# Software pipelining of the delta-rule scan across token blocks, with raised priority for the scan and deferred token scaling in the output projection

A Trainium2 kernel in Tile, reviewed for correctness before it was run.

## The reference

~~~python
import jax, jax.numpy as jnp
from jax import lax
import numpy as np
D_MODEL = 1024
BATCH = 1
SEQ = 2048
DEPTH = 1
N_META = 16
CHUNK = 64
N_PAD = CHUNK - N_META
DN_HEADS = 4
DN_DK = 128
DN_DV = 128
CONV_K = 4
GLA_HEADS = 4
GLA_DK = 64
GLA_DV = 128
GLA_RANK = 16
GLA_NORMALIZER = 16.0
D_FF = 4 * D_MODEL
EPS = 1e-6
DN_QK = DN_HEADS * DN_DK
DN_V = DN_HEADS * DN_DV
GLA_QK = GLA_HEADS * GLA_DK
GLA_V = GLA_HEADS * GLA_DV
MIX_WIDTH = DN_V + GLA_V
SPLITS = (DN_QK, DN_QK, DN_V, DN_V, DN_HEADS, DN_HEADS, GLA_QK, GLA_QK, GLA_V, GLA_V, GLA_RANK)
IN_WIDTH = DN_QK * 2 + DN_V * 2 + DN_HEADS * 2 + GLA_QK * 2 + GLA_V * 2 + GLA_RANK
kernel_name = "hymba_gdn_gla_hybrid"
def rmsnorm(x, g):
    xf = x.astype(jnp.float32)
    y = xf * lax.rsqrt(jnp.mean(xf * xf, axis=-1, keepdims=True) + EPS)
    return (y * g.astype(jnp.float32)).astype(x.dtype)
def l2norm(x):
    xf = x.astype(jnp.float32)
    return xf * lax.rsqrt(jnp.sum(xf * xf, axis=-1, keepdims=True) + EPS)
def causal_conv(x, w):
    K = w.shape[0]
    T = x.shape[1]
    xp = jnp.pad(x, ((0, 0), (K - 1, 0), (0, 0)))
    y = xp[:, 0:T] * w[0]
    for i in range(1, K):
        y = y + xp[:, i:i + T] * w[i]
    return y
def to_head_chunks(x, n_heads):
    B, T, W = x.shape
    return x.reshape(B, T // CHUNK, CHUNK, n_heads, W // n_heads).transpose(0, 3, 1, 2, 4)
def scalar_chunks(x):
    B, T, H = x.shape
    return x.reshape(B, T // CHUNK, CHUNK, H).transpose(0, 3, 1, 2)
def from_head_chunks(o):
    B, H, N, C, d = o.shape
    return o.transpose(0, 2, 3, 1, 4).reshape(B, N * C, H, d)
def gated_delta_chunked(q, k, v, beta, g):
    B, H, N, C, dk = q.shape
    dv = v.shape[-1]
    q = q * (dk ** -0.5)
    gc = jnp.cumsum(g, axis=-1)
    tril = jnp.tril(jnp.ones((C, C), dtype=bool))
    strict = jnp.tril(jnp.ones((C, C), dtype=bool), -1)
    decay = jnp.exp(jnp.where(tril, gc[..., :, None] - gc[..., None, :], -jnp.inf))
    kb = k * beta[..., None]
    a = jnp.einsum('bhncd,bhnsd->bhncs', kb, k) * decay
    m = jnp.eye(C, dtype=jnp.float32) + jnp.where(strict, a, 0.0)
    rhs = jnp.concatenate([v * beta[..., None], kb * jnp.exp(gc)[..., None]], axis=-1)
    sol = lax.linalg.triangular_solve(m, rhs, left_side=True, lower=True, unit_diagonal=True)
    u = sol[..., :dv]
    w = sol[..., dv:]
    attn = jnp.einsum('bhncd,bhnsd->bhncs', q, k) * decay
    qg = q * jnp.exp(gc)[..., None]
    kd = k * jnp.exp(gc[..., -1:] - gc)[..., None]
    glast = jnp.exp(gc[..., -1])
    def step(S, xs):
        u_c, w_c, attn_c, qg_c, kd_c, gl_c = xs
        v_new = u_c - jnp.einsum('bhcd,bhde->bhce', w_c, S)
        o = jnp.einsum('bhcd,bhde->bhce', qg_c, S) + jnp.einsum('bhcs,bhse->bhce', attn_c, v_new)
        S = S * gl_c[..., None, None] + jnp.einsum('bhcd,bhce->bhde', kd_c, v_new)
        return S, o
    xs = (jnp.moveaxis(u, 2, 0), jnp.moveaxis(w, 2, 0), jnp.moveaxis(attn, 2, 0),
          jnp.moveaxis(qg, 2, 0), jnp.moveaxis(kd, 2, 0), jnp.moveaxis(glast, 2, 0))
    S0 = jnp.zeros((B, H, dk, dv), jnp.float32)
    _, o = lax.scan(step, S0, xs)
    return jnp.moveaxis(o, 0, 2)
def gla_chunked(q, k, v, g):
    B, H, N, C, dk = q.shape
    dv = v.shape[-1]
    q = q * (dk ** -0.5)
    b = jnp.cumsum(g, axis=-2)
    bref = b[..., C // 2:C // 2 + 1, :]
    qi = q * jnp.exp(b - bref)
    ki = k * jnp.exp(bref - b)
    tril = jnp.tril(jnp.ones((C, C), dtype=bool))
    A = jnp.where(tril, jnp.einsum('bhncd,bhnsd->bhncs', qi, ki), 0.0)
    o_intra = jnp.einsum('bhncs,bhnse->bhnce', A, v)
    qg = q * jnp.exp(b)
    kd = k * jnp.exp(b[..., -1:, :] - b)
    glast = jnp.exp(b[..., -1, :])
    def step(S, xs):
        qg_c, kd_c, v_c, gl_c = xs
        o = jnp.einsum('bhcd,bhde->bhce', qg_c, S)
        S = S * gl_c[..., None] + jnp.einsum('bhcd,bhce->bhde', kd_c, v_c)
        return S, o
    xs = (jnp.moveaxis(qg, 2, 0), jnp.moveaxis(kd, 2, 0), jnp.moveaxis(v, 2, 0), jnp.moveaxis(glast, 2, 0))
    S0 = jnp.zeros((B, H, dk, dv), jnp.float32)
    _, o_inter = lax.scan(step, S0, xs)
    return o_intra + jnp.moveaxis(o_inter, 0, 2)
def hybrid_layer(x, valid, norm1_g, w_in, conv_w, a_log, dt_bias, dn_norm_g,
                 gla_w2, gla_b, gla_norm_g, w_out, norm2_g, w_up, w_down):
    B, T, _ = x.shape
    vmask = valid[None, :, None]
    h = jnp.where(vmask, rmsnorm(x, norm1_g), 0).astype(x.dtype)
    proj = h @ w_in
    offs = [0]
    for s in SPLITS:
        offs.append(offs[-1] + s)
    (dq, dk_, dv, dz, db, da, gq, gk, gv, gr, glr) = [proj[..., offs[i]:offs[i + 1]] for i in range(len(SPLITS))]
    qkv = jax.nn.silu(causal_conv(jnp.concatenate([dq, dk_, dv], axis=-1), conv_w))
    q_dn = l2norm(to_head_chunks(qkv[..., :DN_QK], DN_HEADS))
    k_dn = l2norm(to_head_chunks(qkv[..., DN_QK:2 * DN_QK], DN_HEADS))
    v_dn = to_head_chunks(qkv[..., 2 * DN_QK:], DN_HEADS).astype(jnp.float32)
    beta = jax.nn.sigmoid(db.astype(jnp.float32))
    g_dn = -jnp.exp(a_log.astype(jnp.float32)) * jax.nn.softplus(da.astype(jnp.float32) + dt_bias.astype(jnp.float32))
    g_dn = jnp.where(vmask, g_dn, 0.0)
    o_dn = from_head_chunks(gated_delta_chunked(q_dn, k_dn, v_dn, scalar_chunks(beta), scalar_chunks(g_dn)))
    o_dn = rmsnorm(o_dn, dn_norm_g) * jax.nn.silu(dz.reshape(B, T, DN_HEADS, DN_DV).astype(jnp.float32))
    o_dn = o_dn.reshape(B, T, DN_V)
    g_gla = jax.nn.log_sigmoid((glr @ gla_w2 + gla_b).astype(jnp.float32)) / GLA_NORMALIZER
    g_gla = jnp.where(vmask, g_gla, 0.0)
    o_gla = gla_chunked(to_head_chunks(gq, GLA_HEADS).astype(jnp.float32),
                        to_head_chunks(gk, GLA_HEADS).astype(jnp.float32),
                        to_head_chunks(gv, GLA_HEADS).astype(jnp.float32),
                        to_head_chunks(g_gla, GLA_HEADS))
    o_gla = rmsnorm(from_head_chunks(o_gla), gla_norm_g) * jax.nn.silu(gr.reshape(B, T, GLA_HEADS, GLA_DV).astype(jnp.float32))
    o_gla = o_gla.reshape(B, T, GLA_V)
    mix = jnp.concatenate([o_dn, o_gla], axis=-1).astype(x.dtype)
    x = x + mix @ w_out
    h2 = rmsnorm(x, norm2_g)
    x = x + jnp.square(jax.nn.relu(h2 @ w_up)) @ w_down
    return x
def setup_inputs(seed: int = 0) -> dict:
    key = jax.random.key(seed)
    ks = jax.random.split(key, 20)
    f32 = jnp.float32
    x = jax.random.normal(ks[0], (BATCH, SEQ, D_MODEL), f32)
    meta_tokens = jax.random.normal(ks[1], (N_META, D_MODEL), f32)
    norm1_g = 1.0 + 0.02 * jax.random.normal(ks[2], (DEPTH, D_MODEL), f32)
    w_in = jax.random.normal(ks[3], (DEPTH, D_MODEL, IN_WIDTH), f32) * D_MODEL ** -0.5
    conv_w = jax.random.normal(ks[4], (DEPTH, CONV_K, 2 * DN_QK + DN_V), f32) * CONV_K ** -0.5
    a_log = jnp.log(jax.random.uniform(ks[5], (DEPTH, DN_HEADS), f32, 1.0, 16.0))
    dt = jnp.exp(jax.random.uniform(ks[6], (DEPTH, DN_HEADS), f32, math_log(0.001), math_log(0.1)))
    dt_bias = dt + jnp.log(-jnp.expm1(-dt))
    dn_norm_g = 1.0 + 0.02 * jax.random.normal(ks[7], (DEPTH, DN_DV), f32)
    gla_w2 = jax.random.normal(ks[8], (DEPTH, GLA_RANK, GLA_QK), f32) * GLA_RANK ** -0.5
    gla_b = 0.01 * jax.random.normal(ks[9], (DEPTH, GLA_QK), f32)
    gla_norm_g = 1.0 + 0.02 * jax.random.normal(ks[10], (DEPTH, GLA_DV), f32)
    w_out = jax.random.normal(ks[11], (DEPTH, MIX_WIDTH, D_MODEL), f32) * MIX_WIDTH ** -0.5
    norm2_g = 1.0 + 0.02 * jax.random.normal(ks[12], (DEPTH, D_MODEL), f32)
    w_up = jax.random.normal(ks[13], (DEPTH, D_MODEL, D_FF), f32) * D_MODEL ** -0.5
    w_down = jax.random.normal(ks[14], (DEPTH, D_FF, D_MODEL), f32) * D_FF ** -0.5
    final_norm_g = 1.0 + 0.02 * jax.random.normal(ks[15], (D_MODEL,), f32)
    return {"x": x, "meta_tokens": meta_tokens, "norm1_g": norm1_g, "w_in": w_in, "conv_w": conv_w,
            "a_log": a_log, "dt_bias": dt_bias, "dn_norm_g": dn_norm_g, "gla_w2": gla_w2, "gla_b": gla_b,
            "gla_norm_g": gla_norm_g, "w_out": w_out, "norm2_g": norm2_g, "w_up": w_up, "w_down": w_down,
            "final_norm_g": final_norm_g}
def math_log(v):
    return float(np.log(v))
def reference(x, meta_tokens, norm1_g, w_in, conv_w, a_log, dt_bias, dn_norm_g, gla_w2, gla_b,
              gla_norm_g, w_out, norm2_g, w_up, w_down, final_norm_g):
    B = x.shape[0]
    pad = jnp.zeros((B, N_PAD, D_MODEL), x.dtype)
    meta = jnp.broadcast_to(meta_tokens.astype(x.dtype)[None], (B, N_META, D_MODEL))
    h = jnp.concatenate([pad, meta, x], axis=1)
    T = h.shape[1]
    valid = jnp.arange(T) >= N_PAD
    for l in range(DEPTH):
        h = hybrid_layer(h, valid, norm1_g[l], w_in[l], conv_w[l], a_log[l], dt_bias[l], dn_norm_g[l],
                         gla_w2[l], gla_b[l], gla_norm_g[l], w_out[l], norm2_g[l], w_up[l], w_down[l])
    return rmsnorm(h, final_norm_g)[:, CHUNK:]
_drawn_inputs = setup_inputs
def setup_inputs(seed=0):
    import zlib
    import numpy as np
    out = dict(_drawn_inputs(seed))
    spreads = {}
    factors = {'dn_norm_g': 7.003,
     'gla_b': 8.0,
     'gla_norm_g': 6.291,
     'norm2_g': 3.431,
     'final_norm_g': 2.85}
    for name, (base, spread) in spreads.items():
        noise = np.random.default_rng([zlib.crc32(name.encode()), seed]).standard_normal(out[name].shape)
        drawn = base * np.exp(spread * noise) if base else spread * noise
        out[name] = __import__('jax').numpy.asarray(drawn.astype(out[name].dtype))
    for name, factor in factors.items():
        out[name] = (out[name] * factor).astype(out[name].dtype)
    return out
~~~

## The kernel before

This version passed the check below.

Parts that the change does not touch are left out, as marked.

~~~python
from contextlib import ExitStack
import numpy as np
import concourse.bass as bass
import concourse.tile as tile
from concourse import mybir
from concourse._compat import with_exitstack
F32 = mybir.dt.float32
F32R = mybir.dt.float32r
I32 = mybir.dt.int32
AF = mybir.ActivationFunctionType
ALU = mybir.AluOpType
PSUM = bass.MemoryType.PSUM
DRAM = bass.MemoryType.DRAM
D = 1024
SEQ = 2048
NMETA = 16
EPS = 1e-6
TB = 512
NB = SEQ // TB
C = 128
NCH = SEQ // C
NK = D // 128
NTOK = 390
NEG = -1.0e30
HP = 300
SH = 2.0**-24
# ... lines 27 to 34 left out
def hybrid_kernel(ctx: ExitStack, tc: tile.TileContext, I: dict, out: bass.AP):
    nc = tc.nc
    V, A, G, T = nc.vector, nc.scalar, nc.gpsimd, nc.tensor
    cp = ctx.enter_context(tc.tile_pool(name="const", bufs=1))
    dp = ctx.enter_context(tc.tile_pool(name="scratch", bufs=1, space=DRAM))
    mmp = ctx.enter_context(tc.tile_pool(name="mmp", bufs=4, space=PSUM))
    wp = ctx.enter_context(tc.tile_pool(name="wts", bufs=2))
    wstack = ctx.enter_context(ExitStack())
    wk = wstack.enter_context(tc.tile_pool(name="work", bufs=2))
    def const(name, shape, src=None, dt=F32):
        t = cp.tile(shape, dt, name=name)
# ... lines 46 to 51 left out
    def mm(name):
        return mmp.tile([128, 512], F32, name=name, tag="mm")
    def h4(t):
        return t.rearrange("p (h c) -> p h c", h=4)
    def t512(name):
        return wk.tile([128, 512], F32, name=name, tag="t512", bufs=4)
    def k4(name, q=wk):
        return q.tile([128, D], F32, name=name, tag="k4", bufs=4)
    def av(name, dt=F32, q=wk):
        return q.tile([128, TB + 4], dt, name=name, tag="av", bufs=8)
    def act(name, q=wk):
        hi = q.tile([128, TB], F32R, name=f"{name}h", tag="ah", bufs=8)
        lo = q.tile([128, TB], F32R, name=f"{name}l", tag="al", bufs=8)
        return hi, lo
    def rsqrt(pool, name, ss, p, n, scale, eps, r=None):
        u = pool.tile([128, n], F32, name=f"{name}_u", tag=f"rsu{n}")
        V.tensor_scalar(out=u[:p], in0=ss, scalar1=scale, scalar2=eps, op0=ALU.mult, op1=ALU.add)
        if r is None:
            r = pool.tile([128, n], F32, name=f"{name}_r", tag=f"rsr{n}")
# ... lines 71 to 74 left out
    def wchunk(src, n, q=wp, eng=V):
        raw = wp.tile([128, 2, 512], F32, name="wraw", tag="wr", bufs=3)
        nc.sync.dma_start(out=raw[:, :, 0:n], in_=src)
        hi = q.tile([128, 2, 512], F32R, name="whi", tag="wh")
        lo = q.tile([128, 2, 512], F32R, name="wlo", tag="wl")
# ... lines 80 to 84 left out
        return raw, hi, lo
    def split(src, hi, lo, scale=None):
        if scale is None:
            A.copy(out=hi, in_=src)
# ... lines 89 to 97 left out
    qkv_d = [dp.tile([128, 12, TB], F32, name=f"qkv_d{b}") for b in range(NB)]
    gv_d = [dp.tile([4, 128, 512], F32, name=f"gv_d{b}") for b in range(NB)]
    gate_d = [dp.tile([4, 128, 1024], F32, name=f"gate_d{b}") for b in range(NB)]
    gla_d = [dp.tile([128, 6, TB], F32, name=f"gla_d{b}") for b in range(NB)]
    gcr_d = [dp.tile([16, 128], F32, name=f"gcr_d{b}") for b in range(NB)]
    gcm_d = dp.tile([4, NMETA], F32, name="gcm_d")
    mix_d = [dp.tile([128, 8, TB], F32, name=f"mix_d{b}") for b in range(NB)]
    xs_d = [dp.tile([128, NK, TB], F32, name=f"xs_d{b}") for b in range(NB)]
    rb_d = [dp.tile([128, TB], F32, name=f"rb_d{b}") for b in range(NB)]
    sq_d = [dp.tile([128, 16, TB], F32, name=f"sq_d{i}") for i in range(7)]
    scan = ctx.enter_context(ExitStack())
    bps = scan.enter_context(tc.tile_pool(name="bps", bufs=4, space=PSUM))
    bp = scan.enter_context(tc.tile_pool(name="scan", bufs=1, side="right"))
    def ps(name):
        return bps.tile([128, 512], F32, name=name, tag="ps")
    tri = bp.tile([128, 128], F32, name="tri")
    madd = bp.tile([128, 128], F32, name="madd")
    mint = bp.tile([128, 128], I32, name="mint")
    beta = [bp.tile([128, 4, 4], F32, name=f"beta{b}") for b in range(NB)]
    gct = [bp.tile([128, 4, 4], F32, name=f"gct{b}") for b in range(NB)]
    beta_m = bp.tile([NMETA, 1, 4], F32, name="beta_m")
    gct_m = bp.tile([NMETA, 1, 4], F32, name="gct_m")
    S = bp.tile([128, 4, 128], F32, name="S")
    Sg = bp.tile([128, 4, 128], F32, name="Sg")
    G.memset(Sg, 0.0)
    kqv_m = bp.tile([128, 12, NMETA], F32, name="kqv_m")
    gla_m = bp.tile([128, 4, NMETA], F32, name="gla_m")
    gv_m = bp.tile([128, 4, 128], F32, name="gv_m", tag="gate", bufs=2)[0:NMETA].rearrange("p h c -> p (h c)")
    def phase_a(b, kc, late=None):
        convw, tails, g1, ealog, dtb, w2, gb, rmask = kc
        meta = b == 0
        def log1p(e, p, shape, tag):
            q = t512("l1p") if shape == [512] else wk.tile([128] + shape, F32, name="l1p", tag=tag)
# ... lines 131 to 143 left out
        rt = wk.tile([128, 4], F32, name="rt", tag="rt")
        rb = wk.tile([128, 512], F32, name="rb", tag="rb", bufs=1)
        if meta:
            hm = wk.tile([128, NK, 32], F32, name="hm", tag="hm", bufs=1)
# ... lines 148 to 152 left out
            eq = wk.tile([128, 2, NMETA], F32, name="eq", tag="eq", bufs=1)
        def stats():
            if late is not None:
                late(0)
            ss = wk.tile([128, 4], F32, name="ss", tag="ss")
# ... lines 158 to 164 left out
            for t in range(4):
                dg = wk.tile([128, 128], F32, name="dg", tag="dg")
# ... lines 167 to 169 left out
            if meta:
# ... lines 171 to 174 left out
                ssm = wk.tile([128, 1], F32, name="ssm", tag="ssm", bufs=1)
# ... lines 176 to 183 left out
        stages = []
        def step(between):
            for job in list(stages):
                if between or not job[1]:
# ... lines 188 to 236 left out
        def scalars(sm, p, nt, bt, gc, gcr):
            w = [128, nt, 4]
            def tl(name):
                return wk.tile(w, F32, name=name, tag="sm4", bufs=8)
# ... lines 241 to 259 left out
            row = wk.tile([16, 128], F32, name="gcrow", tag="gcrow", bufs=1)
# ... lines 261 to 284 left out
        sm = wk.tile([128, 4, 24], F32, name="sm", tag="sm", bufs=1)
# ... lines 286 to 323 left out
        def conv_group(i):
            def meta_c(pm):
# ... lines 326 to 329 left out
                y = wk.tile([128, 4, NMETA], F32, name="ym", tag="ym", bufs=1)
                z = wk.tile([128, 4, NMETA], F32, name="zm", tag="zm", bufs=1)
# ... lines 332 to 364 left out
        if meta:
            smm = wk.tile([128, 1, 24], F32, name="smm", tag="smm", bufs=1)
            raw_m = wk.tile([128, 12, NMETA + 3], F32, name="raw_m", tag="raw_m", bufs=1)
# ... lines 368 to 381 left out
    def b2k(name, tag, bufs, dt=F32):
        return bp.tile([128, 4, 128], dt, name=name, tag=tag, bufs=bufs)
    ATs = [bp.tile([128, 4, 128], F32, name=f"AT{i}") for i in range(1)]
# ... lines 385 to 394 left out
    def dn_pre(c):
# ... lines 396 to 398 left out
        if c is not None:
            b, t = divmod(c, 4)
            kqv = bp.tile([128, 12, 128], F32, name="kqv", tag="kqv", bufs=2)
# ... lines 402 to 411 left out
        ss = bp.tile([128, 8], F32, name="ss8", tag="ss8", bufs=2)
# ... lines 413 to 425 left out
        nkh = bp.tile([128, 4], F32, name="nkh", tag="nkh", bufs=5)
        V.tensor_scalar(out=nkh[:p], in0=ss[:p, 0:4], scalar1=0.5, scalar2=2 * EPS, op0=ALU.mult, op1=ALU.add)
        V.tensor_tensor(out=nkh[:p], in0=nkh[:p], in1=rk[:p, 0:4], op=ALU.mult)
        brk2 = bp.tile([128, 4], F32, name="brk2", tag="brk2", bufs=5)
        V.tensor_tensor(out=brk2[:p], in0=rk[:p, 0:4], in1=rk[:p, 0:4], op=ALU.mult)
        V.tensor_tensor(out=brk2[:p], in0=brk2[:p], in1=bt[:p], op=ALU.mult)
        nbrk2 = bp.tile([128, 4], F32, name="nbrk2", tag="nbrk2", bufs=2)
        V.tensor_scalar(out=nbrk2[:p], in0=brk2[:p], scalar1=-1.0, scalar2=None, op0=ALU.mult)
        if c is not None:
            rq = bp.tile([128, 4], F32, name="rq", tag="rq", bufs=5)
            V.tensor_scalar(out=rq, in0=rk[:, 4:8], scalar1=float(128**-0.5), scalar2=None, op0=ALU.mult)
            r["rq"] = rq
        ngc = bp.tile([128, 4], F32, name="ngc", tag="ngc", bufs=2)
        V.tensor_scalar(out=ngc[:p], in0=gc[:p], scalar1=-1.0, scalar2=None, op0=ALU.mult)
        egd = bp.tile([128, 4], F32, name="egd", tag="egd", bufs=2)
# ... lines 441 to 453 left out
        U = b2k("U", "U", 4)
# ... lines 455 to 467 left out
    def dn_inverse(rs):
# ... lines 469 to 471 left out
        L = 4 * nq * len(rs)
        name = "m" if meta else str(rs[0]["c"])
        d1 = dp.tile([L, w, w], F32, name=f"inv_u{name}")
        d2 = dp.tile([L, w, w], F32, name=f"inv_v{name}")
# ... lines 476 to 480 left out
        v = bp.tile([64, 1024], F32, name="inv_v", tag="inv_v", bufs=1)
        tm = bp.tile([64, 256], F32, name="inv_t", tag="inv_t", bufs=1)
# ... lines 483 to 502 left out
    def dn_levels(rs):
        for r in rs:
            U = vt = r["U"]
# ... lines 506 to 538 left out
    def post(po, scale, gate, mix):
        sq = b2k("sq", "tmp", 6)
        ms = bp.tile([128, 4], F32, name="ms", tag="ms", bufs=2)
# ... lines 542 to 547 left out
        if scale is not None:
            V.tensor_tensor(out=f, in0=f, in1=scale, op=ALU.mult)
        for h in range(4):
            V.scalar_tensor_tensor(
                out=mix[:, h, :], in0=h4(po)[:, h, :], scalar=f[:, h : h + 1], in1=gate[:, h, :], op0=ALU.mult, op1=ALU.mult
            )
    def dn_rec(r, gate, mix, first):
# ... lines 555 to 557 left out
        if c is not None:
            b, t = divmod(c, 4)
            kqv = bp.tile([128, 12, 128], F32, name="kqv", tag="kqv", bufs=2)
# ... lines 561 to 569 left out
        A.activation(out=egc[:, :, 0:p], in_=gcb[:, :, 0:p], func=AF.Exp)
        if c is not None:
            kg = b2k("kg", "tmp", 6)
            qg = b2k("qg", "tmp", 6)
# ... lines 574 to 583 left out
        V.tensor_tensor(out=vs[:p], in0=h4(py)[:p], in1=bc4(brk2[:p], 128, p), op=ALU.mult)
        if c is not None:
            po = ps("po")
            for h in range(4):
# ... lines 588 to 594 left out
        else:
            for h in range(4):
                V.scalar_tensor_tensor(
                    out=S[:, h, :], in0=S[:, h, :], scalar=egc[:, h, p - 1 : p], in1=h4(pu)[:, h, :], op0=ALU.mult, op1=ALU.add
                )
        if c is not None:
            post(po, r["rq"], gate, mix)
    NRM = 1.0 / 16.0
    def gla_meta():
        n = NMETA
        kd = bp.tile([128, 2, 192], F32, name="kd", tag="kd", bufs=1)
        bv = gla_m[:, 2:4, :]
        V.tensor_tensor(out=kd[:, :, 0:n], in0=bv[:, :, n - 1 : n].broadcast_to([128, 2, n]), in1=bv, op=ALU.subtract)
        A.activation(out=kd[:, :, 0:n], in_=kd[:, :, 0:n], func=AF.Exp, scale=NRM)
        V.tensor_tensor(out=kd[:, :, 0:n], in0=kd[:, :, 0:n], in1=gla_m[:, 0:2, :], op=ALU.mult)
        pt = ps("pkd")
        for j in range(2):
            T.transpose(pt[:n, j * 128 : (j + 1) * 128], kd[:, j, 0:n], ident)
        kdt = bp.tile([128, 2, 128], F32, name="gkdt", tag="gkdt", bufs=1)
        A.copy(out=kdt[:n], in_=pt[:n, 0:256].rearrange("p (a b) -> p a b", a=2))
        pu = ps("pgu")
        for h in range(4):
# ... lines 617 to 627 left out
    def gla(c, gate, mix):
        b, t = divmod(c, 4)
        gl = bp.tile([128, 6, 128], F32, name="gl", tag="gl", bufs=1)
        nc.sync.dma_start(out=gl, in_=gla_d[b][:, :, t * 128 : (t + 1) * 128])
        gv = bp.tile([128, 512], F32, name="gv", tag="gv", bufs=1)
# ... lines 633 to 635 left out
        def t1k(name):
            return bp.tile([128, 2, 128], F32, name=name, tag="g1k", bufs=3)
# ... lines 638 to 641 left out
        qi = bp.tile([128, 2, 128], F32, name="qi", tag="qi", bufs=1)
        ki = bp.tile([128, 2, 128], F32, name="ki", tag="ki", bufs=1)
        A.activation(out=qi, in_=dq, func=AF.Exp, scale=NRM)
        A.activation(out=ki, in_=dq, func=AF.Exp, scale=-NRM)
        V.tensor_tensor(out=qi, in0=qi, in1=gl[:, 0:2, :], op=ALU.mult)
        V.tensor_tensor(out=ki, in0=ki, in1=gl[:, 2:4, :], op=ALU.mult)
        eb = t1k("eb")
        A.activation(out=eb, in_=bv, func=AF.Exp, scale=NRM)
        dl = t1k("dl")
        V.tensor_tensor(out=c64(dl), in0=b4[:, :, :, 63:64].broadcast_to([128, 2, 2, 64]), in1=b4, op=ALU.subtract)
        A.activation(out=dl, in_=dl, func=AF.Exp, scale=NRM)
        qg = bp.tile([128, 2, 192], F32, name="gqg", tag="gqg", bufs=1)
        kd = bp.tile([128, 2, 192], F32, name="kd", tag="kd", bufs=1)
# ... lines 655 to 657 left out
        ga = bp.tile([128, 2], F32, name="gall", tag="gall", bufs=2)
# ... lines 659 to 685 left out
        kdt = bp.tile([128, 2, 128], F32, name="gkdt", tag="gkdt", bufs=1)
        A.copy(out=kdt, in_=pt[:, 0:256].rearrange("p (a b) -> p a b", a=2))
        po = ps("pog")
        for h in range(4):
# ... lines 690 to 713 left out
    def scan_meta():
        r = dn_pre(None)
        dn_inverse([r])
        dn_rec(r, None, None, True)
        gla_meta()
    late_mix = []
    def flush_mix(keep=0):
        while len(late_mix) > keep:
            c, i, mix = late_mix.pop(0)
            b, t = divmod(c, 4)
            pm = ps("pmix")
            for h in range(4):
                T.transpose(h4(pm)[:, h, :], mix[:, h, :], ident)
            mt = b2k("mixt", "tmp", 6)
            A.copy(out=mt, in_=h4(pm))
            nc.sync.dma_start(out=mix_d[b][:, 4 * i : 4 * i + 4, t * 128 : (t + 1) * 128], in_=mt)
    def scan_block(b):
        rs = [dn_pre(4 * b + t) for t in range(4)]
        flush_mix()
        dn_inverse(rs)
        for t, r in enumerate(rs):
            c = r["c"]
            for i in (1, 0):
                gate = b2k("gate", "gate", 2)
                nc.sync.dma_start(out=gate.rearrange("p h c -> p (h c)"), in_=gate_d[b][t][:, i * 512 : (i + 1) * 512])
                mix = b2k("mix", "mix", 2)
                if i == 0:
                    dn_levels([r])
                    dn_rec(r, gate, mix, False)
                else:
                    gla(c, gate, mix)
                flush_mix()
                late_mix.append((c, i, mix))
        if b == NB - 1:
            flush_mix()
    def token_scale(terms, bank, dgt, rsp, n=512):
        nt = n // 128
        pf = [bank("pf") for _ in range(nt if len(terms) > 1 else 1)]
        u = rsp("n3_u")
        for x in terms:
            for t in range(nt):
                o = pf[0][:, t : t + 1] if len(terms) == 1 else pf[t][:, 0:1]
                T.matmul(o, lhsT=x[:, t * 128 : (t + 1) * 128], rhs=ones[:, 0:1], start=x is terms[0], stop=x is terms[-1])
        f = rsp("n3_r")
        w = nt // len(pf)
        for t, p in enumerate(pf):
            V.tensor_scalar(
# ... lines 761 to 764 left out
        for t in range(nt):
# ... lines 766 to 768 left out
            else:
                A.activation(out=dg, in_=ident, func=AF.Copy, scale=f[:, t : t + 1])
            T.matmul(pb[:, t * 128 : (t + 1) * 128], lhsT=ones, rhs=dg, start=True, stop=True)
        return pb[:, 0:n]
    def square_sum(tot, x, first, tmp, eng=G):
        if first:
            A.activation(out=tot, in_=x, func=AF.Square)
            return
        sq = tmp("sqk")[:, 0 : x.shape[-1]]
        A.activation(out=sq, in_=x, func=AF.Square)
        eng.tensor_tensor(out=tot, in0=tot, in1=sq, op=ALU.add)
    def tail_part(kc):
        g2, fg, gain = kc
        ev = ctx.enter_context(tc.tile_pool(name="ev", bufs=1, reuse_waits="tile"))
        def e512(name, tag, bufs, dt=F32):
            return ev.tile([128, TB], dt, name=name, tag=tag, bufs=bufs)
        small = [
            lambda name: ev.tile([128, 128], F32, name=name, tag="dge", bufs=1),
            lambda name: ev.tile([128, 4], F32, name=name, tag=name, bufs=2),
        ]
        sqt = lambda name: e512(name, "sq", 2)
        def raws():
            s = ctx.enter_context(ExitStack())
            pool = s.enter_context(tc.tile_pool(name="raw", bufs=1, reuse_waits="tile"))
            return s, [[pool.tile([128, TB], F32, name=n, tag=n, bufs=4) for _ in range(4)] for n in ("b11", "b12", "b22", "b21")]
        raw_s, x7 = raws()
        b11, b12, b22, b21 = x7
        def wo_block(b, x):
            mx = []
            for k in range(NK):
                m = e512("mixk", "wh" if k % 2 else "wl", 1)
                nc.sync.dma_start(out=m, in_=mix_d[b][:, k, :])
                o = [e512(f"mx{y}", "x", 16, F32R) for y in "hl"]
                split(m, *o, gain[:, k // 4 : k // 4 + 1])
                mx.append(o)
            tot = e512("tot", "tot", 1)
            for half in range(2):
                banks = [mm("pc") for _ in range(4)]
                for c in range(4):
                    _, wh, wl = wchunk(I["wo"][half, c], 512)
                    for j in range(4):
                        js = slice(j * 128, (j + 1) * 128)
                        for k2 in range(2):
                            mm3(banks[j], (wh[:, k2, js], wl[:, k2, js]), mx[2 * c + k2], c == 0 and k2 == 0, c == 3 and k2 == 1)
                for j in range(4):
                    k = 4 * half + j
                    t = x[k] if x else e512("x", "r", 4)
                    nc.sync.dma_start(out=t, in_=I["xT"][b, k])
                    V.tensor_tensor(out=t, in0=t, in1=banks[j], op=ALU.add)
                    nc.sync.dma_start(out=xs_d[b][:, k, :], in_=t)
                    square_sum(tot, t, k == 0, sqt)
            rb = token_scale([tot], mm, *small)
            if x:
                norm(x, rb)
            else:
                t = e512("x", "r", 4)
                A.copy(out=t, in_=rb)
                nc.sync.dma_start(out=rb_d[b], in_=t)
        def norm(x, rb):
            for k in range(NK):
                V.scalar_tensor_tensor(out=x[k], in0=x[k], scalar=g2[:, k : k + 1], in1=rb, op0=ALU.mult, op1=ALU.mult)
        wo_block(0, b11 + b21)
        wo_block(1, b12 + b22)
        wo_block(2, None)
        wo_block(3, None)
        scan.close()
        mm2p = ctx.enter_context(tc.tile_pool(name="mm2", bufs=4, space=PSUM))
        turn = [0]
        def bank2(name):
            return mm2p.tile([128, 512], F32, name=name, tag="mm")
        def bank(name):
            turn[0] ^= 1
            return bank2(name) if turn[0] else mm(name)
        opa = ctx.enter_context(tc.tile_pool(name="opa", bufs=1, side="right", reuse_waits="tile"))
        def wpair(hi, lo, x):
            with tc.high_priority(offset=HP):
                A.copy(out=hi, in_=x)
                V.tensor_tensor(out=lo, in0=x, in1=hi.bitcast(F32), op=ALU.subtract)
        def wtile():
            return [wp.tile([128, 2, 512], F32R, name=f"w7{x}", tag=f"w{x}") for x in "hl"]
        def halves(hi, lo):
            return [(hi[:, i], lo[:, i]) for i in range(2)]
        y_d = [dp.tile([128, NK, TB], F32, name=f"y_d{i}") for i in range(2)]
        def kept(name):
            return e512(name, "x", 16)
        def layer1(raw_s, x7, later):
            b11, b12, b22, b21 = x7
            s = ctx.enter_context(ExitStack())
            opb = s.enter_context(tc.tile_pool(name="opb", bufs=1, side="right", reuse_waits="tile"))
            ops = {}
            s7t = [opb.tile([128, 2, 512], F32, name="s7", tag="s7", bufs=2)]
            def operand(name, pool, tag, src):
                o = [[pool.tile([128, TB], F32R, name=f"{name}{x}", tag=f"{tag}{x}", bufs=n) for _ in range(4)] for x, n in tag_bufs(tag)]
# ... lines 862 to 869 left out
            def t1s():
                return [opb.tile([128, TB], F32, name="t1", tag="t1", bufs=4) for _ in range(4)]
            def four(tiles):
                return [x[:, i] for x in tiles for i in range(2)]
            operand("B11", opa, "o", b11)
            operand("B21", opa, "o", b21)
            t1 = t1s()
            comb(t1, b12, b11)
            operand("B22", opb, "B22", b22)
            t3 = four([s7t.pop(0), opb.tile([128, 2, 512], F32, name="s7", tag="s7", bufs=2)])
            comb(t3, b22, b12)
            comb(b11, t3, b11, ALU.add)
            operand("T2", opb, "T2", b11)
            operand("T1", opb, "T1", t1)
            t4 = t1s()
            comb(t4, b21, b11)
            raw_s.close()
            opc_s = ctx.enter_context(ExitStack())
            opc = opc_s.enter_context(tc.tile_pool(name="opc", bufs=1, reuse_waits="tile"))
            operand("T3", opc, "T3", t3)
            operand("T4", opc, "T4", t4)
            for g in range(16):
                ra, rc = [wp.tile([128, 2, 512], F32, name="w7", tag="wr", bufs=3) for _ in range(2)]
                nc.sync.dma_start(out=ra, in_=I["up7"][g][:, 0:2, :])
                nc.sync.dma_start(out=rc, in_=I["up7"][g][:, 2:4, :])
                s12, s34 = [opb.tile([128, 2, 512], F32, name="s7", tag="s7", bufs=2) for _ in range(2)]
# ... lines 896 to 898 left out
                w["A11"], w["A12"] = halves(hi, lo)
                with tc.high_priority(offset=HP):
                    V.tensor_tensor(out=s12[:, 0], in0=rc[:, 0], in1=rc[:, 1], op=ALU.add)
                    V.tensor_tensor(out=s12[:, 1], in0=s12[:, 0], in1=ra[:, 0], op=ALU.subtract)
                hi, lo = wtile()
                wpair(hi, lo, s12)
                w["S1"], w["S2"] = halves(hi, lo)
                with tc.high_priority(offset=HP):
                    V.tensor_tensor(out=s34[:, 0], in0=ra[:, 0], in1=rc[:, 0], op=ALU.subtract)
                    V.tensor_tensor(out=s34[:, 1], in0=ra[:, 1], in1=s12[:, 1], op=ALU.subtract)
                hi, lo = wtile()
                wpair(hi, lo, s34)
                w["S3"], w["S4"] = halves(hi, lo)
                hi, lo = [e512("w22", f"w{x}", 1, F32R) for x in "hl"]
                wpair(hi, lo, rc[:, 1])
                w["A22"] = (hi, lo)
                def prod(a, b):
# ... lines 916 to 919 left out
                    return o
                r1, u, r5, u2 = [e512("r", "r", 4) for _ in range(4)]
                q11, q21, q12, q22 = [kept(f"q{i}") for i in (11, 21, 12, 22)]
                p = prod("A11", "B11")
                A.copy(out=r1, in_=p)
                p = prod("A12", "B21")
                V.tensor_tensor(out=q11, in0=p, in1=r1, op=ALU.add)
                p = prod("S2", "T2")
                V.tensor_tensor(out=u, in0=p, in1=r1, op=ALU.add)
                p = prod("S1", "T1")
                A.copy(out=r5, in_=p)
                G.tensor_tensor(out=q12, in0=u, in1=r5, op=ALU.add)
                p = prod("S3", "T3")
# ... lines 933 to 946 left out
                V.tensor_tensor(out=c1, in0=q12, in1=q11, op=ALU.subtract)
                V.tensor_tensor(out=c3, in0=q22, in1=q12, op=ALU.subtract)
                V.tensor_tensor(out=c2, in0=c3, in1=q11, op=ALU.add)
                V.tensor_tensor(out=q21, in0=q21, in1=c2, op=ALU.subtract)
                for i, x in ((3, c1), (4, c3), (5, c2), (6, q21)):
                    nc.sync.dma_start(out=sq_d[i][:, g, :], in_=x)
                if later and g in (0, 1):
                    later[g]()
            opc_s.close()
            s.close()
        def layer2(b0, last):
            dn_s = ctx.enter_context(ExitStack())
            dn = dn_s.enter_context(tc.tile_pool(name="dn", bufs=1, side="right", reuse_waits="tile"))
            E, S4 = [], {}
            def d512(name, bufs=1):
                return dn.tile([128, 512], F32, name=name, tag=name, bufs=bufs)
# ... lines 963 to 965 left out
            br0 = [dn.tile([128, 2, 512], F32, name="br", tag="br", bufs=4) for _ in range(4)]
            def moving(srcs, g, cols=slice(0, TB)):
                m = len(srcs)
                n = cols.stop - cols.start
                br = br0.pop(0) if br0 else dn.tile([128, 2, 512], F32, name="br", tag="br", bufs=4)
                for i, q in enumerate(srcs):
                    nc.sync.dma_start(out=br[:, i, 0:n], in_=sq_d[q][:, g, cols])
                hi, lo = [dn.tile([128, 2, 512], F32R, name=f"b{x}", tag=f"b{x}", bufs=2) for x in "hl"]
# ... lines 974 to 980 left out
            def wraw(g, sel):
                r = wp.tile([128, 2, 512], F32, name="w7", tag="wr", bufs=3)
                nc.sync.dma_start(out=r, in_=I["dn7"][g][:, sel, :])
                return r
            def banks8():
                return [[mm("p7") for _ in range(4)], [bank2("p7") for _ in range(4)]]
            def yt(name):
                return [kept(name) for _ in range(4)]
            def residual(o, blk, m0):
                for m in range(4):
                    t = e512("xr", "r", 4)
                    nc.sync.dma_start(out=t, in_=xs_d[b0 + blk][:, m0 + m, :])
                    V.tensor_tensor(out=o[m], in0=o[m], in1=t, op=ALU.add)
            def split_s4(g):
                hi = dn.tile([128, 512], F32R, name="s4h", tag="s4h", bufs=16)
                A.copy(out=hi, in_=E[g])
                if g in (1, 9):
                    lo = dn.tile([128, 512], F32R, name="s4l", tag="s4l", bufs=2)
                else:
                    lo = opa.tile([128, 512], F32R, name="s4l", tag="oh" if g < 8 else "ol", bufs=8)
                V.tensor_tensor(out=lo, in0=E[g], in1=hi.bitcast(F32), op=ALU.subtract)
                S4[g] = (hi, lo)
            bk = banks8()
            for g in range(16):
                r = wraw(g, slice(0, 2))
                hi, lo = wtile()
                wpair(hi, lo, r)
                step(bk, halves(hi, lo), moving((0, 1), g), g)
                V.tensor_tensor(out=r[:, 0], in0=r[:, 0], in1=r[:, 1], op=ALU.add)
                E.append(opa.tile([128, 512], F32, name="ek", tag="oh" if g < 8 else "ol", bufs=8))
                A.copy(out=E[g], in_=r[:, 0])
            r1, c11 = yt("r1"), yt("c11")
            for m in range(4):
                with tc.high_priority(offset=HP):
                    A.copy(out=r1[m], in_=bk[0][m])
                    V.tensor_tensor(out=c11[m], in0=bk[1][m], in1=r1[m], op=ALU.add)
            residual(c11, 0, 0)
            bk = banks8()
            for g in range(16):
                r = wraw(g, slice(2, 4))
                t = s10.pop(0) if s10 else d512("s1", 2)
                with tc.high_priority(offset=HP):
                    V.tensor_tensor(out=t, in0=r[:, 0], in1=r[:, 1], op=ALU.add)
                hi, lo = wtile()
                wpair(hi[:, 0], lo[:, 0], t)
                wpair(hi[:, 1], lo[:, 1], r[:, 1])
                step(bk, halves(hi, lo), moving((3, 6), g), g)
                V.tensor_tensor(out=E[g], in0=E[g], in1=t, op=ALU.subtract)
                if last and g % 2:
                    split_s4(g)
            r5, c21 = yt("r5"), yt("c21")
            for m in range(4):
                with tc.high_priority(offset=HP):
                    A.copy(out=r5[m], in_=bk[0][m])
                    V.tensor_copy(out=c21[m], in_=bk[1][m])
            residual(c21, 0, 4)
            bk = banks8()
            for g in range(16):
                a11 = d512("a11", 3)
                nc.sync.dma_start(out=a11, in_=I["dn7"][g][:, 0, :])
                r = wraw(g, slice(2, 4))
                t = dn.tile([128, 2, 512], F32, name="s3", tag="s3", bufs=1)
                with tc.high_priority(offset=HP):
                    V.tensor_tensor(out=t[:, 1], in0=a11, in1=r[:, 0], op=ALU.subtract)
                    V.tensor_tensor(out=t[:, 0], in0=r[:, 1], in1=t[:, 1], op=ALU.subtract)
                hi, lo = wtile()
                wpair(hi, lo, t)
                step(bk, halves(hi, lo), moving((5, 4), g), g)
                if last and g % 2 == 0:
                    split_s4(g)
            for m in range(4):
                with tc.high_priority(offset=HP):
                    V.tensor_tensor(out=r1[m], in0=r1[m], in1=bk[0][m], op=ALU.add)
                    u3 = e512("u3", "r", 4)
                    V.tensor_tensor(out=u3, in0=r1[m], in1=bk[1][m], op=ALU.add)
                V.tensor_tensor(out=c21[m], in0=c21[m], in1=u3, op=ALU.add)
                V.tensor_tensor(out=r1[m], in0=r1[m], in1=r5[m], op=ALU.add)
# ... lines 1058 to 1061 left out
            def scaled(blk, top, low, cs, fb):
                fs = (fb0.pop(0) if fb0 else d512("fb7", 2))[:, 0 : cs.stop - cs.start]
                A.copy(out=fs, in_=fb)
                for k in range(NK):
                    x = (top if k < 4 else low)[k % 4][:, cs]
                    V.scalar_tensor_tensor(out=x, in0=x, scalar=fg[:, k : k + 1], in1=fs, op0=ALU.mult, op1=ALU.mult)
                    c0 = (b0 + blk) * TB
                    nc.sync.dma_start(out=out[128 * k : 128 * (k + 1), c0 + cs.start : c0 + cs.stop], in_=x)
            if not last:
                nxt = raws()
                load_raws(nxt[1], b0 + 2)
                for k in range(NK):
                    square_sum(tots[0], (c11 + c21)[k], k == 0, sqt)
                    nc.sync.dma_start(out=y_d[0][:, k, :], in_=(c11 + c21)[k])
                for m in range(4):
                    square_sum(tots[1], c22[m], m == 0, sqt)
                    nc.sync.dma_start(out=y_d[1][:, 4 + m, :], in_=c22[m])
                bk = [mm("p7") for _ in range(4)]
                for g in range(16):
                    hi, lo = [x[:, 0] for x in wtile()]
                    wpair(hi, lo, E[g])
                    step([bk], [(hi, lo)], moving((2,), g), g)
                for m in range(4):
                    with tc.high_priority(offset=HP):
                        V.tensor_tensor(out=c12[m], in0=c12[m], in1=bk[m], op=ALU.add)
                    square_sum(tots[1], c12[m], False, sqt)
                    nc.sync.dma_start(out=y_d[1][:, m, :], in_=c12[m])
                for i in range(2):
                    fb = e512("fbl", "tot", 1)
                    A.copy(out=fb, in_=token_scale([tots[i]], bank2, *small))
                    nc.sync.dma_start(out=rb_d[b0 + i], in_=fb)
                def later(i):
                    def go():
                        fb = e512("fbl", "tot", 1)
                        nc.sync.dma_start(out=fb, in_=rb_d[b0 + i])
                        for k in range(NK):
                            x = kept("y")
# ... lines 1099 to 1101 left out
                    return go
                dn_s.close()
                return nxt, [later(i) for i in range(2)]
            def final2():
                for k in range(NK):
                    square_sum(tots[0], (c11 + c21)[k], k == 0, sqt)
                fb = token_scale([tots[0]], bank2, *small)
                scaled(0, c11, c21, slice(0, TB), fb)
            def final3(h):
# ... lines 1111 to 1113 left out
                for m in range(4):
                    x = c12[m][:, cs]
                    if h and m == 3:
                        sq = sqt("sq")[:, 0:256]
                        A.activation(out=sq, in_=x, func=AF.Square)
                        more.append(sq)
                    else:
                        square_sum(t, x, False, sqt, V if h else G)
                fb = token_scale(more, bank2, *small, 256)
                scaled(1, c12, c22, cs, fb)
            for k in range(4):
                square_sum(tots[1], c22[k], k == 0, sqt)
            for h in range(2):
                cs = slice(256 * h, 256 * h + 256)
                bk = [mm("p7") for _ in range(4)]
                for g in range(16):
                    b = moving((2,), g, cs)[0]
                    for m in range(4):
                        js = slice(m * 128, (m + 1) * 128)
                        mm3(bk[m][:, 0:256], [x[:, js] for x in S4[g]], b, g == 0, g == 15)
                    if h == 0 and g == 2:
                        final2()
                    if h and g == 2:
                        final3(0)
                for m in range(4):
                    with tc.high_priority(offset=HP):
                        V.tensor_tensor(out=c12[m][:, cs], in0=c12[m][:, cs], in1=bk[m][:, 0:256], op=ALU.add)
            final3(1)
        def load_raws(x7, b0):
            b11, b12, b22, b21 = x7
            for b, x in ((b0, b11 + b21), (b0 + 1, b12 + b22)):
                rb = e512("rb", "wh" if b % 2 else "wl", 1)
                nc.sync.dma_start(out=rb, in_=rb_d[b])
                for k in range(NK):
                    nc.sync.dma_start(out=x[k], in_=xs_d[b][:, k, :])
                norm(x, rb)
        layer1(raw_s, x7, None)
        (raw_s, x7), later = layer2(0, False)
        layer1(raw_s, x7, later)
        layer2(2, True)
    def small(name, shape, src=None):
        t = wk.tile(shape, F32, name=name, bufs=1)
        if src is not None:
            nc.sync.dma_start(out=t, in_=src)
        return t
    g1 = small("g1", [128, NK], I["g1"])
    ealog = small("ealog", [128, 4])
    dtb = small("dtb", [128, 4])
    w2 = small("w2", [16, 256])
    gb = small("gb", [128, 2])
    convw = small("convw", [128, 12, 4])
    tails = small("tails", [128, 12, 3])
    rmask = small("rmask", [128, 512])
    g2 = const("g2", [128, NK])
    gain = const("gain", [128, 2])
# ... lines 1169 to 1180 left out
                nc.sync.dma_start(out=t, in_=I[k])
            V.tensor_scalar(out=gain, in0=gain, scalar1=0.5, scalar2=None, op0=ALU.mult)
    ka = (convw, tails, g1, ealog, dtb, w2, gb, rmask)
    kc = (g2, fg, gain)
    phase_a(0, ka, late_consts)
    scan_meta()
    for b in range(NB):
        if b + 1 == NB:
            wstack.close()
        scan_block(b)
        if b + 1 < NB:
            phase_a(b + 1, ka)
    tail_part(kc)
def _layout(i):
    c = np.ascontiguousarray
    x = np.asarray(i["x"])[0]
    w_in = np.asarray(i["w_in"])[0]
    def tiles(w, groups):
        n = w.shape[1] // groups
# ... lines 1200 to 1203 left out
    a = {
        "x": x,
        "xT": x.reshape(NB, TB, NK, 128).transpose(0, 2, 3, 1),
        "meta": np.asarray(i["meta_tokens"]),
        "metaT": np.asarray(i["meta_tokens"]).reshape(NMETA, NK, 128).transpose(2, 1, 0),
# ... lines 1209 to 1229 left out
def build(arrays):
    import concourse.bacc as bacc
    nc = bacc.Bacc("TRN2", target_bir_lowering=False, num_devices=1)
    ins = {
        k: nc.dram_tensor(f"in_{k}_dram", v.shape, mybir.dt.from_np(v.dtype), kind="ExternalInput").ap()
        for k, v in arrays.items()
    }
    out = nc.dram_tensor("out_0_dram", (D, SEQ), F32, kind="ExternalOutput").ap()
    with tile.TileContext(nc, schedule_with_timeline_sim=True) as tc:
        hybrid_kernel(tc, ins, out)
    return nc
# ... lines 1241 to 1247 left out
~~~

## The change

The change keeps TensorE busy where the scan and the output projection used to stall. Projection of block b+1 is issued ahead of the scan of block b, the scan runs at raised priority, each chunk prepares the chunk four places on, and the triangular merge levels run one chunk early. In the output projection, the norm factor of a block is no longer computed at the block's end. It is handed on as a closure and computed between the two halves of the next block, or in the first trip of the first feed-forward layer, so its short dependent chain hides behind large matmuls.

~~~diff
--- before.py
+++ after.py
@@ -726,27 +726,30 @@
                 T.transpose(h4(pm)[:, h, :], mix[:, h, :], ident)
             mt = b2k("mixt", "tmp", 6)
             A.copy(out=mt, in_=h4(pm))
             nc.sync.dma_start(out=mix_d[b][:, 4 * i : 4 * i + 4, t * 128 : (t + 1) * 128], in_=mt)
-    def scan_block(b):
-        rs = [dn_pre(4 * b + t) for t in range(4)]
-        flush_mix()
+    def scan_block(b, rs):
         dn_inverse(rs)
+        nxt = []
+        dn_levels(rs[0:1])
         for t, r in enumerate(rs):
             c = r["c"]
             for i in (1, 0):
                 gate = b2k("gate", "gate", 2)
                 nc.sync.dma_start(out=gate.rearrange("p h c -> p (h c)"), in_=gate_d[b][t][:, i * 512 : (i + 1) * 512])
                 mix = b2k("mix", "mix", 2)
                 if i == 0:
-                    dn_levels([r])
+                    dn_levels(rs[t + 1 : t + 2])
                     dn_rec(r, gate, mix, False)
                 else:
                     gla(c, gate, mix)
                 flush_mix()
                 late_mix.append((c, i, mix))
-        if b == NB - 1:
+            if b + 1 < NB:
+                nxt.append(dn_pre(c + 4))
+        if b + 1 == NB:
             flush_mix()
+        return nxt
     def token_scale(terms, bank, dgt, rsp, n=512):
         nt = n // 128
         pf = [bank("pf") for _ in range(nt if len(terms) > 1 else 1)]
         u = rsp("n3_u")
@@ -792,46 +795,52 @@
             pool = s.enter_context(tc.tile_pool(name="raw", bufs=1, reuse_waits="tile"))
             return s, [[pool.tile([128, TB], F32, name=n, tag=n, bufs=4) for _ in range(4)] for n in ("b11", "b12", "b22", "b21")]
         raw_s, x7 = raws()
         b11, b12, b22, b21 = x7
-        def wo_block(b, x):
+        def wo_block(b, x, between=None):
             mx = []
             for k in range(NK):
                 m = e512("mixk", "wh" if k % 2 else "wl", 1)
                 nc.sync.dma_start(out=m, in_=mix_d[b][:, k, :])
                 o = [e512(f"mx{y}", "x", 16, F32R) for y in "hl"]
                 split(m, *o, gain[:, k // 4 : k // 4 + 1])
                 mx.append(o)
-            tot = e512("tot", "tot", 1)
+            tot = None
             for half in range(2):
                 banks = [mm("pc") for _ in range(4)]
                 for c in range(4):
                     _, wh, wl = wchunk(I["wo"][half, c], 512)
                     for j in range(4):
                         js = slice(j * 128, (j + 1) * 128)
                         for k2 in range(2):
                             mm3(banks[j], (wh[:, k2, js], wl[:, k2, js]), mx[2 * c + k2], c == 0 and k2 == 0, c == 3 and k2 == 1)
+                if half == 0:
+                    if between is not None:
+                        between()
+                    tot = e512("tot", "tot", 1)
                 for j in range(4):
                     k = 4 * half + j
                     t = x[k] if x else e512("x", "r", 4)
                     nc.sync.dma_start(out=t, in_=I["xT"][b, k])
                     V.tensor_tensor(out=t, in0=t, in1=banks[j], op=ALU.add)
                     nc.sync.dma_start(out=xs_d[b][:, k, :], in_=t)
-                    square_sum(tot, t, k == 0, sqt)
-            rb = token_scale([tot], mm, *small)
-            if x:
-                norm(x, rb)
-            else:
-                t = e512("x", "r", 4)
-                A.copy(out=t, in_=rb)
-                nc.sync.dma_start(out=rb_d[b], in_=t)
+                    square_sum(tot, t, k == 0, sqt, V)
+            def scale(bk=mm):
+                rb = token_scale([tot], bk, *small)
+                if x:
+                    norm(x, rb)
+                else:
+                    t = e512("x", "r", 4)
+                    A.copy(out=t, in_=rb)
+                    nc.sync.dma_start(out=rb_d[b], in_=t)
+            return scale
         def norm(x, rb):
             for k in range(NK):
                 V.scalar_tensor_tensor(out=x[k], in0=x[k], scalar=g2[:, k : k + 1], in1=rb, op0=ALU.mult, op1=ALU.mult)
-        wo_block(0, b11 + b21)
-        wo_block(1, b12 + b22)
-        wo_block(2, None)
-        wo_block(3, None)
+        sc = wo_block(0, b11 + b21)
+        sc = wo_block(1, b12 + b22, sc)
+        sc2 = wo_block(2, None, sc)
+        sc3 = wo_block(3, None, sc2)
         scan.close()
         mm2p = ctx.enter_context(tc.tile_pool(name="mm2", bufs=4, space=PSUM))
         turn = [0]
         def bank2(name):
@@ -949,9 +958,9 @@
                 V.tensor_tensor(out=c2, in0=c3, in1=q11, op=ALU.add)
                 V.tensor_tensor(out=q21, in0=q21, in1=c2, op=ALU.subtract)
                 for i, x in ((3, c1), (4, c3), (5, c2), (6, q21)):
                     nc.sync.dma_start(out=sq_d[i][:, g, :], in_=x)
-                if later and g in (0, 1):
+                if later and g < len(later):
                     later[g]()
             opc_s.close()
             s.close()
         def layer2(b0, last):
@@ -1146,9 +1155,9 @@
                 nc.sync.dma_start(out=rb, in_=rb_d[b])
                 for k in range(NK):
                     nc.sync.dma_start(out=x[k], in_=xs_d[b][:, k, :])
                 norm(x, rb)
-        layer1(raw_s, x7, None)
+        layer1(raw_s, x7, [sc3])
         (raw_s, x7), later = layer2(0, False)
         layer1(raw_s, x7, later)
         layer2(2, True)
     def small(name, shape, src=None):
@@ -1183,14 +1192,16 @@
     ka = (convw, tails, g1, ealog, dtb, w2, gb, rmask)
     kc = (g2, fg, gain)
     phase_a(0, ka, late_consts)
     scan_meta()
+    rs = [dn_pre(t) for t in range(4)]
     for b in range(NB):
-        if b + 1 == NB:
-            wstack.close()
-        scan_block(b)
         if b + 1 < NB:
             phase_a(b + 1, ka)
+        else:
+            wstack.close()
+        with tc.high_priority(offset=2500):
+            rs = scan_block(b, rs)
     tail_part(kc)
 def _layout(i):
     c = np.ascontiguousarray
     x = np.asarray(i["x"])[0]
~~~

## The check

The check is the build for the chip, then a run in the instruction-level simulator with its race detector on. The run must end, and the outputs must be finite and agree with the reference within bounds. The ways it can end:

A. it passes
B. a data race: two accesses to the same memory (SBUF, PSUM or DRAM) that nothing orders, a PSUM bank conflict among them
C. a semaphore race: a wait that different increments can meet, or an increment or clear that is not ordered with a wait and can change what the wait sees
D. deadlock or hang: instructions wait on each other for ever, whether the build finds the cycle, the simulator stops, or the run times out
E. NaN or inf turns up in an output or on the way
F. wrong values: finite, but they differ from the reference by more than the check allows
G. a read of memory that was never written or still holds another tile's data, or an access out of bounds
H. the build refuses the kernel: no space, an operand or instruction that the hardware rules do not allow, or a check of the builder such as low-precision accumulation
I. the chip stops the program with an error

## The review, before the run

**Scan order.** `phase_a(b + 1, ka)` now precedes `scan_block(b, rs)` in the code. `dn_pre(c + 4)` therefore reads `qkv_d`, `beta` and `gct` entries of block b+1 that are already written. These are separate tiles per block, so nothing is overwritten early. `wstack.close()` still comes after the last `phase_a` and before the last scan.

**Scan slots.** `U` has 4 slots. At `dn_pre(c + 4)`, `dn_rec` of chunk c has been issued, so three old tiles and the new ones fit. `nkh`, `brk2` and `rq` have 5. `U = vt = r["U"]` suggests the merge works in place, so running `dn_levels(rs[t + 1 : t + 2])` early needs no new result slot. For t=3 the slice is empty. The single `ATs` tile would matter only if `dn_levels` left a result there for `dn_rec`; those lines are not shown.

**mix and gate.** Dropping the early `flush_mix()` leaves one pending `mix` across the block boundary. With the new one that makes 2 of 2, and the flush follows `gla`. The last block still flushes.

**Priority.** As far as shown, the scan's SBUF and PSUM tiles come from `bp` and `bps`, and phase A's from `wk`, `wp` and `mmp`. Offset 2500 reorders ready work but does not make the two share a slot tag.

**Closures.** Each `scale` captures its own `tot`, `x` and `b`. Block 0 is normalised inside block 1 and block 1 inside block 2, both before `layer1` reads the raws. `rb_d[2]` and `rb_d[3]` are written before `load_raws(nxt[1], b0 + 2)`. The move of the sum to `V` does not change its arithmetic. `tot` has one slot, but the old one is freed by the `pf` matmuls before the new one is needed.

**PSUM in wo_block.** This place deserves the least trust. `mmp` has `bufs=4`, and `banks = [mm("pc") for _ in range(4)]` takes all four. `between()` is called after those matmuls but before the loop that reads the banks. It runs `token_scale([tot], bk, *small)` with `bk=mm`, so `pf` is a fifth tile of tag `mm`. It must wait until some `V.tensor_tensor(out=t, in0=t, in1=banks[j], op=ALU.add)` has run.

- Block 1: `t` is a raw tile `x[k]`. The add does not depend on `between()`, so the scheduler may place it first. A bank is freed and `pf` proceeds.
- Block 2: `t = e512("x", "r", 4)`, while `between()` belongs to block 1 and normalises raw tiles. It takes no `r` tile, so the adds run and free the banks.
- Block 3: `between()` is `sc2`, whose `x` is None. It executes `t = e512("x", "r", 4)` and `A.copy(out=t, in_=rb)`. That copy is the first write of an `r` tile, and it precedes in the code the four `r` tiles that block 3's first half loads from `I["xT"][b, k]`.

Tiles of one tag are first written in code order. Block 3 then gives this chain:

1. `pf` of `sc2` needs an `mm` slot, and all four are held by block 3's first-half banks.
2. A bank is freed only after its add into `t`.
3. That `t` is an `r` tile whose first write, the DMA, must follow the first write of `sc2`'s `r` tile.
4. `sc2`'s `r` tile is written from `rb`, which comes from the scale matmul, which needs `pf`.

This is a cycle through two tags. Free `r` slots do not break it, because it is the write order that holds the DMA back. The old code called `token_scale` after both halves had issued all bank reads, so it had no such cycle. `sc3` in `layer1` comes after those reads too.

**Other classes.** No new access escapes Tile's tracking, so a race is unlikely. No pool grows, so space is unchanged. Shapes and dtypes are unchanged.

Chances: A 18%, B 2%, C 1%, D 69%, E 1%, F 4%, G 2%, H 2%, I 1%.

Forecast: D

## The result

The version deadlocked.

~~~text
DeadlockException: Deadlock detected!
Tile pf_12449 (needed by I-12451, InstMatmult from kernel.py::759) is waiting for a slot of tag 'mm' of pool 'mmp' (bufs=4); all of that tag's slots are held by pc_12325, pc_12326, pc_12327, pc_12328.
Tile whi_12567 (needed by I-12569, InstTensorCopy from kernel.py::81) is waiting for a slot of tag 'wh' of pool 'wts' (bufs=2); all of that tag's slots are held by whi_12507, whi_12537.
Tile w7_12809 (needed by I-12811, InstDMACopy from kernel.py::903) is waiting for a slot of tag 'wr' of pool 'wts' (bufs=3); all of that tag's slots are held by w7_12808, wraw_12565, wraw_12595.
If the tiles on a line above must be live at the same time, raise bufs= for their tag or give some of them another tag.
  line 1255, in kernel: nc = build(arrays)
  line 1249, in build: with tile.TileContext(nc, schedule_with_timeline_sim=True) as tc:
~~~

## The repair

A later version passed the same check. Against the failing version:

~~~diff
--- before.py
+++ after.py
@@ -809,28 +809,28 @@
                 banks = [mm("pc") for _ in range(4)]
                 for c in range(4):
                     _, wh, wl = wchunk(I["wo"][half, c], 512)
                     for j in range(4):
                         js = slice(j * 128, (j + 1) * 128)
                         for k2 in range(2):
                             mm3(banks[j], (wh[:, k2, js], wl[:, k2, js]), mx[2 * c + k2], c == 0 and k2 == 0, c == 3 and k2 == 1)
                 if half == 0:
                     if between is not None:
-                        between()
+                        between(ps)
                     tot = e512("tot", "tot", 1)
                 for j in range(4):
                     k = 4 * half + j
                     t = x[k] if x else e512("x", "r", 4)
                     nc.sync.dma_start(out=t, in_=I["xT"][b, k])
                     V.tensor_tensor(out=t, in0=t, in1=banks[j], op=ALU.add)
                     nc.sync.dma_start(out=xs_d[b][:, k, :], in_=t)
                     square_sum(tot, t, k == 0, sqt, V)
-            def scale(bk=mm):
+            def scale(bk):
                 rb = token_scale([tot], bk, *small)
                 if x:
                     norm(x, rb)
                 else:
                     t = e512("x", "r", 4)
                     A.copy(out=t, in_=rb)
                     nc.sync.dma_start(out=rb_d[b], in_=t)
             return scale
         def norm(x, rb):
@@ -954,19 +954,19 @@
                     nc.sync.dma_start(out=sq_d[i][:, g, :], in_=x)
                 nc.sync.dma_start(out=sq_d[1][:, g, :], in_=q21)
                 V.tensor_tensor(out=c1, in0=q12, in1=q11, op=ALU.subtract)
                 V.tensor_tensor(out=c3, in0=q22, in1=q12, op=ALU.subtract)
                 V.tensor_tensor(out=c2, in0=c3, in1=q11, op=ALU.add)
                 V.tensor_tensor(out=q21, in0=q21, in1=c2, op=ALU.subtract)
                 for i, x in ((3, c1), (4, c3), (5, c2), (6, q21)):
                     nc.sync.dma_start(out=sq_d[i][:, g, :], in_=x)
                 if later and g < len(later):
-                    later[g]()
+                    later[g](bank)
             opc_s.close()
             s.close()
         def layer2(b0, last):
             dn_s = ctx.enter_context(ExitStack())
             dn = dn_s.enter_context(tc.tile_pool(name="dn", bufs=1, side="right", reuse_waits="tile"))
             E, S4 = [], {}
             def d512(name, bufs=1):
                 return dn.tile([128, 512], F32, name=name, tag=name, bufs=bufs)
             tots = [d512("tot7", 2) for _ in range(2)]
@@ -1094,19 +1094,19 @@
                     with tc.high_priority(offset=HP):
                         V.tensor_tensor(out=c12[m], in0=c12[m], in1=bk[m], op=ALU.add)
                     square_sum(tots[1], c12[m], False, sqt)
                     nc.sync.dma_start(out=y_d[1][:, m, :], in_=c12[m])
                 for i in range(2):
                     fb = e512("fbl", "tot", 1)
                     A.copy(out=fb, in_=token_scale([tots[i]], bank2, *small))
                     nc.sync.dma_start(out=rb_d[b0 + i], in_=fb)
                 def later(i):
-                    def go():
+                    def go(bk):
                         fb = e512("fbl", "tot", 1)
                         nc.sync.dma_start(out=fb, in_=rb_d[b0 + i])
                         for k in range(NK):
                             x = kept("y")
                             nc.sync.dma_start(out=x, in_=y_d[i][:, k, :])
                             V.scalar_tensor_tensor(out=x, in0=x, scalar=fg[:, k : k + 1], in1=fb, op0=ALU.mult, op1=ALU.mult)
                             nc.sync.dma_start(out=out[128 * k : 128 * (k + 1), (b0 + i) * TB : (b0 + i + 1) * TB], in_=x)
                     return go
                 dn_s.close()
~~~

## Which parts matter

Each of these was run through the same check:

- only the part of the repair at lines 818 to 818 (from `between()`) of the failing version: passed the check

## Why

**The fault.** These lines close a cycle in the last call, `sc3 = wo_block(3, None, sc2)`.

- `banks = [mm("pc") for _ in range(4)]` takes all four slots of tag `mm`.
- `between()` runs after the matmuls into those banks and before the loop that reads them. Its default, `def scale(bk=mm):`, makes `pf` a further `mm` tile.
- `sc2` was made by block 2, where `x` is None, so it runs `t = e512("x", "r", 4)` and `A.copy(out=t, in_=rb)`. Block 3's own tiles, `t = x[k] if x else e512("x", "r", 4)`, share tag `r` and are first written later in the code.

**Code order in block 3, first half.** The four `pc` banks are written. Then come `pf`, the scale matmuls and `sc2`'s write of its `r` tile. Last come the DMA into block 3's first `r` tile and the add that reads `banks[0]`.

**The cycle.** `pf` waits for an add to free a bank. The add waits for its `r` tile. That tile's first write must follow `sc2`'s first write of tag `r`, and `sc2`'s write needs `rb`, which comes from `pf`.

**The numbers agree.** The printed tiles put one weight chunk every 30 numbers: `whi_12507`, `whi_12537`, `whi_12567`. Four chunks from 12329, just after `pc_12328`, fill the numbers up to 12448, and the next number is `pf_12449`. So the holders are first-half banks and the waiter is the closure's tile.

With `wraw_12565` two before `whi_12567`, the next half's chunks start at 12505, 12535, 12565 and 12595. The next `wr` holder is `w7_12808`, a feed-forward tile, so this half is the second one of block 3.

**The other two lines follow.** Second-half matmuls need `mm` banks that come after `pf`, so `whi_12507` and `whi_12537` are not released. `whi_12567` then has no slot, and `wraw_12565` and `wraw_12595` stay unread. `w7_12809` waits behind them.

**Why blocks 1 and 2 got through.** They also ask for `pf` with four banks held. Their closures come from blocks 0 and 1, where `x` is a list of raw tiles, and `norm(x, rb)` takes no `r` tile. Their adds can be scheduled ahead of `pf`.

**The repair.** `between(ps)` at line 818 draws `pf` and the scale bank from pool `bps`. That pool is still open, because `scan.close()` comes later, and the scan's own tiles of that pool all come before these calls in the code. `pf` then needs no `pc` bank, and the cycle is gone. This cures the fault.

Line 818 alone passed the check. `def scale(bk):`, `later[g](bank)` and `def go(bk):` are therefore not needed for the cure. With line 818 alone, `sc3` still used the default `mm` in `layer1` and built. The changes to `scan_block`, to the calls of `dn_pre` and to the priority stand unaltered in the passing version, so they are not the cause either.

**The tool's hint.** Raising `bufs` of `mm` has no room here. `mmp` and `bps` take four tiles of [128, 512] fp32 each, one bank apiece, and the Trainium skill's PSUM page gives eight banks of 2 KiB per partition.

**Not settled.** The message does not print the wait on tag `r`. It is inferred from the first-write rule and from blocks 1 and 2 passing. Giving `sc2`'s tile another tag should also break the cycle (not run).

## On a chip

No harm reaches a chip from this version, because the cycle over slots stops the build while `TileContext` schedules, so there is no program to run. This rests on the tool message, whose trace ends in `build`.

## The review in hindsight

The forecast and the cause were both right. The deciding step was comparing the three calls instead of stopping at the fifth `mm` tile. That tile alone is harmless in blocks 1 and 2, since the adds may run first.

The review then saw that only `sc2` executes `t = e512("x", "r", 4)` ahead of block 3's own `r` tiles, and that "it is the write order that holds the DMA back". The tool's first line, and the pass with line 818 alone, fit that chain. The review did not foresee the further waits on `wh` and `wr`, but those only follow from the stuck `pf`.

Its clearance of the scan part also held, since those changes remain in the passing version.

## What to carry to other kernels

When a computation is deferred into the middle of another one, list every tile it takes, by tag, and ask which slots are full at the new place. A full tag need not block the build while the readers that free it can still be scheduled first. It becomes a deadlock when those readers need a tile of a second tag whose first write must follow the deferred code's own write of that tag, and that write depends on the tile that waits for the full tag. Check each call separately, because an argument such as `x` being None can add the second tag in some calls and not in others; drawing the deferred banks from another pool cured it here.
